# A change to a kernel

A Trainium2 kernel in Tile. Each change is traced through the code before it is run; then its result is given, and at the end why.

## The inputs

From the reference program:

~~~python
D_MODEL = 1024
BATCH = 1
SEQ = 1024
DEPTH = 1
PLE_DIM = 256
HEAD_DIM = 64
DIFF_HEADS = 4
DIFF_QK = 2 * HEAD_DIM
DIFF_V = 2 * HEAD_DIM
DIFF_WIDTH = DIFF_HEADS * DIFF_V
DIL_HEADS = 8
DIL_WIDTH = DIL_HEADS * HEAD_DIM
DIL_PATTERNS = ((128, 1), (512, 4), (2048, 16))
MIX_WIDTH = DIFF_WIDTH + DIL_WIDTH
Q_BLOCK = 128
NORM_EPS = 1e-6
MASK_VALUE = -1e30
IN_SPLIT_SIZES = (
    DIFF_HEADS * DIFF_QK,
    DIFF_HEADS * DIFF_QK,
    DIFF_WIDTH,
    DIL_WIDTH,
    DIL_WIDTH,
    DIL_WIDTH,
    MIX_WIDTH,
)
IN_WIDTH = sum(IN_SPLIT_SIZES)
IN_SPLIT_IDX = tuple(int(v) for v in np.cumsum(IN_SPLIT_SIZES)[:-1])
kernel_name = "hymba_diff_dilated_alibi_ple_encoder"
_drawn_inputs = setup_inputs
def setup_inputs(seed: int = 0) -> dict:
    key = jax.random.key(seed)
    ks = jax.random.split(key, 20)
    f32 = jnp.float32
    def gain(k, n):
        return 1.0 + 0.02 * jax.random.normal(k, (DEPTH, n), f32)
    return {
        "x": jax.random.normal(ks[0], (BATCH, SEQ, D_MODEL), f32),
        "p": jax.random.normal(ks[1], (DEPTH, BATCH, SEQ, PLE_DIM), f32),
        "mix_norm_g": gain(ks[2], D_MODEL),
        "w_in": jax.random.normal(ks[3], (DEPTH, D_MODEL, IN_WIDTH), f32) * D_MODEL ** -0.5,
        "diff_q_norm_g": gain(ks[4], HEAD_DIM),
        "diff_k_norm_g": gain(ks[5], HEAD_DIM),
        "lambda_q1": 0.1 * jax.random.normal(ks[6], (DEPTH, HEAD_DIM), f32),
        "lambda_k1": 0.1 * jax.random.normal(ks[7], (DEPTH, HEAD_DIM), f32),
        "lambda_q2": 0.1 * jax.random.normal(ks[8], (DEPTH, HEAD_DIM), f32),
        "lambda_k2": 0.1 * jax.random.normal(ks[9], (DEPTH, HEAD_DIM), f32),
        "diff_sub_norm_g": gain(ks[10], DIFF_V),
        "dil_q_norm_g": gain(ks[11], HEAD_DIM),
        "dil_k_norm_g": gain(ks[12], HEAD_DIM),
        "w_out": jax.random.normal(ks[13], (DEPTH, MIX_WIDTH, D_MODEL), f32) * MIX_WIDTH ** -0.5,
        "ple_norm_g": gain(ks[14], D_MODEL),
        "w_ple_gate": jax.random.normal(ks[15], (DEPTH, D_MODEL, D_MODEL), f32) * D_MODEL ** -0.5,
        "w_ple_proj": jax.random.normal(ks[16], (DEPTH, PLE_DIM, D_MODEL), f32) * PLE_DIM ** -0.5,
    }
def setup_inputs(seed=0):
    import zlib
    import numpy as np
    out = dict(_drawn_inputs(seed))
    spreads = {}
    factors = {'mix_norm_g': 4.633,
     'diff_q_norm_g': 8.0,
     'diff_k_norm_g': 8.0,
     'lambda_q1': 7.445,
     'lambda_k2': 8.0,
     'diff_sub_norm_g': 24.464,
     'dil_q_norm_g': 8.0,
     'dil_k_norm_g': 8.0,
     'ple_norm_g': 200.0,
     'p': 3.675,
     'w_ple_gate': 5.254,
     'w_ple_proj': 3.681}
    for name, (base, spread) in spreads.items():
        noise = np.random.default_rng([zlib.crc32(name.encode()), seed]).standard_normal(out[name].shape)
        drawn = base * np.exp(spread * noise) if base else spread * noise
        out[name] = __import__('jax').numpy.asarray(drawn.astype(out[name].dtype))
    for name, factor in factors.items():
        out[name] = (out[name] * factor).astype(out[name].dtype)
    return out
~~~

## The kernel

This version passes the check below. Parts that the changes do not touch are left out, as marked.

~~~python
from contextlib import ExitStack
import concourse.bass as bass
import concourse.tile as tile
from concourse import mybir
from concourse.masks import make_identity
from concourse._compat import with_exitstack
F32 = mybir.dt.float32
F32R = mybir.dt.float32r
F16 = mybir.dt.float16
I32 = mybir.dt.int32
AF = mybir.ActivationFunctionType
ALU = mybir.AluOpType
AX = mybir.AxisListType
PSUM = bass.MemoryType.PSUM
DRAM = bass.MemoryType.DRAM
P = 128
S = 1024
D = 1024
NT = 8
# ... lines 20 to 27 left out
Z_ORDER = (0, 1, 4, 5, 6, 7, 2, 3)
# ... lines 29 to 33 left out
MAN3 = 'PAGDS'
MAN2 = "PG"
ENG = {"P": mybir.EngineType.PE, "D": mybir.EngineType.DVE, "A": mybir.EngineType.Activation, "G": mybir.EngineType.Pool, "S": mybir.EngineType.SP}
# ... lines 37 to 42 left out
FOLD_AT = 1
CL_AT = {(1, 3): (0, 1), (0, 0): (2,)}
LAG = 2
# ... lines 46 to 61 stand in the diff
def tile_hybrid_layer(ctx: ExitStack, tc, xT, w_att, w_z, w_o, w_g, w_p, pT, vec, lamv, tdil, tdiff, outT):
    nc = tc.nc
    V, A, G, T = nc.vector, nc.scalar, nc.gpsimd, nc.tensor
    cst = ctx.enter_context(tc.tile_pool(name="cst", bufs=1, reuse_waits="tile"))
    drm = ctx.enter_context(tc.tile_pool(name="drm", bufs=1, space=DRAM))
    small = ctx.enter_context(tc.tile_pool(name="small", bufs=2, reuse_waits="tile"))
# ... lines 68 to 72 left out
    A.activation(warm, ones, AF.Exp)
    vec_sb = cst.tile([P, NVEC], F32, name="vec_sb")
    nc.sync.dma_start(vec_sb, vec)
    qgain = cst.tile([P, 2], F32, name="qgain")
    V.tensor_scalar_mul(qgain[:, 0:1], vec_sb[:, C_BQ : C_BQ + 1], -0.125)
    V.tensor_scalar_mul(qgain[:, 1:2], vec_sb[:, C_DQ : C_DQ + 1], -0.125)
    neglam = cst.tile([P, 1], F32, name="neglam")
    rstd = cst.tile([P, NT], F32, name="rstd")
    r2 = cst.tile([P, NT], F32, name="r2")
    def newton_start(y, a):
        V.tensor_scalar(out=y.bitcast(I32), in0=a.bitcast(I32), scalar1=1, scalar2=None, op0=ALU.arith_shift_right)
        yield
        V.tensor_scalar(out=y.bitcast(I32), in0=y.bitcast(I32), scalar1=-1.0, scalar2=float(0x5F3759DF), op0=ALU.mult, op1=ALU.add)
        yield
    def newton_steps(y, a, tmp, steps=3):
        yield from newton_start(y, a)
        for _ in range(steps):
            V.tensor_tensor(out=tmp, in0=y, in1=y, op=ALU.mult)
            yield
            V.scalar_tensor_tensor(out=tmp, in0=tmp, scalar=-0.5, in1=a, op0=ALU.mult, op1=ALU.mult)
            yield
            V.scalar_tensor_tensor(out=y, in0=tmp, scalar=1.5, in1=y, op0=ALU.add, op1=ALU.mult)
            yield
    def newton(y, a, tmp):
        for _ in newton_steps(y, a, tmp):
            pass
    qk_d = {n: drm.tile([4, P, 2, S], F32, name=f"{n}_d") for n in ("bq", "bk", "dq", "dk")}
    bv_d = drm.tile([S, 8, 128], F32, name="bv_d")
    dv_d = drm.tile([S, 4, 256], F32, name="dv_d")
    zs_d = drm.tile([3, P, S], F32, name="zs_d")
    rs_d = drm.tile([NT, P], F32, name="rs_d")
    st_d = drm.tile([4, 8, S], F32, name="st_d")
    f_d = drm.tile([2, 8, S], F32, name="f_d")
    split_last = {}
    def split(hi, lo, src, engine=None):
        A.copy(hi, src)
        engine = engine or V
        split_last[engine is G] = engine.tensor_sub(lo, src, hi.bitcast(F32)).ins
    def pool(name, bufs=1, **kw):
        return tc.tile_pool(name=name, bufs=bufs, reuse_waits="tile", **kw)
    for side, n in (("left", 40), ("right", 120)):
# ... lines 114 to 123 stand in the diff
            nc.sync.dma_start(q[half].bitcast(F32), qk_d[nq][ft, rows, a, :])
            nc.sync.dma_start(k[half].bitcast(F32), qk_d[nk][ft, rows, :, :])
    def qk_scale(n):
        return {"bq": qgain[:, 0:1], "dq": qgain[:, 1:2], "bk": vec_sb[:, C_BK : C_BK + 1], "dk": vec_sb[:, C_DK : C_DK + 1]}[n]
    def qk_factor(n, ss, g, tiles=range(NT)):
        ts_, m = slice(tiles[0], tiles[-1] + 1), len(tiles)
        name = f"{n}_{tiles[0]}"
        fac = small.tile([P, NT, g], F32, tag="fac", name=f"fac_{name}")
        tmp = small.tile([P, NT, g], F32, tag="factmp", name=f"factmp_{name}")
        ssn = small.tile([P, NT, g], F32, tag="facs", name=f"facs_{name}")
        V.tensor_mul(ssn[:, ts_], ss[:, ts_], r2[:, ts_, None].broadcast_to([P, m, g]))
        V.tensor_scalar(out=ssn[:, ts_], in0=ssn[:, ts_], scalar1=1.0 / 64, scalar2=EPS, op0=ALU.mult, op1=ALU.add)
        newton(fac[:, ts_], ssn[:, ts_], tmp[:, ts_])
        V.tensor_mul(fac[:, ts_], fac[:, ts_], rstd[:, ts_, None].broadcast_to([P, m, g]))
        return fac
    with ExitStack() as pa:
# ... lines 140 to 142 left out
        px = ExitStack()
        xp = px.enter_context(pool("xp"))
        ps_mm = [pa.enter_context(pool(f"ps_mm{n}", n, space=PSUM)) for n in (2, 4)]
        ps_t = pa.enter_context(pool("ps_t1", 2, space=PSUM))
# ... lines 147 to 153 left out
        def w_split(src, name):
            wh = wp.tile([P, 512], F32R, tag="whi", bufs=13, name=f"wh_{name}")
            wl = wp.tile([P, 512], F32R, tag="wlo", bufs=13, name=f"wl_{name}")
# ... lines 157 to 169 left out
        def qk_sums(c, t, raw, ss):
            sq = up.tile([P, 512], F32, tag="sq", bufs=2, name=f"sq_{c}_{t}")
            A.activation(sq, raw, AF.Square)
            V.reduce_sum(ss[:, t, :], sq.rearrange("p (g w) -> p g w", g=8), axis=AX.X)
        def qk_finish(c, raws, ss, tiles):
            n = CH[c]
            gain = qk_scale(n)
            fac = qk_factor(n, ss, 8) if len(tiles) == NT else qk_factor(n, ss, 8, tiles)
            for i, t in enumerate(tiles):
                raw = raws[t]
                rv = raw.rearrange("p (g w) -> p g w", g=8)
                eng1(MU[i]).tensor_mul(rv, rv, fac[:, t, :, None].broadcast_to([P, 8, 64]))
                tp = ps_t.tile([P, 4, P], F32, tag="t", name=f"tp_{n}_{t}")
                for f in range(4):
                    T.transpose(tp[:, f, :], raw[:, f * P : (f + 1) * P], ident)
                hi = cut_tile(f"hi_{n}_{t}").rearrange("p (f t) -> p f t", f=4)
                lo = cut_tile(f"lo_{n}_{t}").rearrange("p (f t) -> p f t", f=4)
                A.activation(hi, tp, AF.Copy, scale=gain)
                V.scalar_tensor_tensor(out=lo, in0=tp, scalar=gain, in1=hi.bitcast(F32), op0=ALU.mult, op1=ALU.subtract)
                for s_, tl in enumerate((hi, lo)):
                    nc.sync.dma_start(qk_d[n][:, :, s_, t * P : (t + 1) * P].rearrange("f p t -> p f t"), tl.bitcast(F32))
        pw = ps_t.tile([P, 4, P], F32, tag="t", name="warm_up")
        for n in range(WARM):
            T.matmul(pw[:, 0, :], ident, ident, start=True, stop=True)
# ... lines 194 to 202 stand in the diff
        for d in range(8):
            g = vec_sb[:, C_G1 + d : C_G1 + d + 1]
            b, a = divmod(d, 2)
            if a == 0:
                wr0[b] = w_raw(0, b)
            for half in range(2):
                x = x_tile(f"x_{d}_{half}")
                hs = slice(512 * half, 512 * half + 512)
                x_load = nc.sync.dma_start(x, xT[d * P : (d + 1) * P, hs])
                if half == 0:
# ... lines 213 to 220 stand in the diff
                    sqx = xp.tile([P, 512], F32, tag="sq", bufs=2, name=f"sqx_{d}_{half}")
                    A.activation(sqx, x, AF.Square)
                    G.tensor_add(acc[:, hs], acc[:, hs], sqx)
            for t in range(NT):
# ... lines 225 to 233 left out
        V.reduce_sum(lsum, lprod, axis=AX.X)
        A.activation(lsum, lsum, AF.Exp)
        V.tensor_sub(neglam, lsum[:, 1:2], lsum[:, 0:1])
        V.tensor_scalar_add(neglam, neglam, -LAM_INIT)
        with tc.high_priority(offset=R_PRI):
            pst = ps_t.tile([P, 4, P], F32, tag="t", name="tp_ms")
            pstf = pst.rearrange("p a b -> p (a b)")
            for t in range(NT):
                T.matmul(pstf[:, t : t + 1], acc[:, t * P : (t + 1) * P], ones, start=True, stop=True)
            ms = small.tile([P, NT], F32, name="ms")
# ... lines 244 to 249 left out
        def rows(c, t, ps, ss):
            raw = rw.tile([P, 512], F32, tag="raw", bufs=14, name=f"raw_{c}_{t}")
# ... lines 252 to 255 left out
        raws = {t: rows(0, t, ps0[t], ss) for t in range(NT)}
# ... lines 257 to 261 left out
        def chunk(c, wr, done):
            ws = [w_split(wr[d // 2][:, d % 2, :], f"{c}_{d}") for d in range(8)]
# ... lines 264 to 287 left out
    with ExitStack() as pb:
# ... lines 289 to 301 left out
        ps_t = pb.enter_context(pool("ps_t2", 2, space=PSUM))
        ps_s = pb.enter_context(pool("ps_s", 2, space=PSUM))
        ps_o = pb.enter_context(pool("ps_o", 2, space=PSUM))
        waiting = []
# ... lines 306 to 315 left out
        def proj():
# ... lines 317 to 335 left out
            def rows_out(c, t, ps, ss, raws):
                g = 2 * c + t // 4
                assert 4 * g + t % 4 < 6 or divmod(4 * g + t % 4 - 6, 4) in turns_done
                raw = ap_.tile([P, 512], F32, tag="raw", bufs=6, name=f"raw2_{c}_{t}")
# ... lines 340 to 345 left out
            def scale(g, ss, raws):
                n, ts_ = ("dq", "dk")[g // 2], slice(4 * (g % 2), 4 * (g % 2) + 4)
# ... lines 348 to 372 left out
                    (V if MU2[t] == "V" else G).tensor_mul(rv, rv, fac[:, t, :, None].broadcast_to([P, 8, 64]))
            def cut(g, p_, fh, tp):
# ... lines 375 to 377 left out
                hi, lo = (aq.tile([P, 2, 256], F32R, tag=f"qk{k}", bufs=2, name=f"{k}2_{g}_{p_}_{fh}") for k in ("hi", "lo"))
# ... lines 379 to 382 left out
            def turned(g, raws):
                for _ in range(TURN_WAIT):
                    yield
                for p_ in range(2):
                    for fh in range(2):
                        tp = ps_t.tile([P, 2, 2, P], F32, tag="t", name=f"tp2_{g}_{p_}_{fh}")
                        for f in range(2):
                            for a in range(2):
                                T.transpose(tp[:, f, a, :], raws[2 * p_ + a][0][:, (2 * fh + f) * P : (2 * fh + f + 1) * P], ident)
# ... lines 392 to 401 left out
            for c in range(3):
                for t in range(8):
                    if c < 2 and t % 4 == 0:
                        ss, raws = small.tile([P, 4, 8], F32, tag="ss", name=f"ss2_{c}_{t}"), []
                    ps = ps_m.tile([P, 512], F32, tag="m", name=f"mm2_{c}_{t}")
# ... lines 407 to 417 stand in the diff
                    if c == 2:
                        waiting.append([OUT_AT, lambda t=t, ps=ps: v_out(t, ps)])
                        continue
                    waiting.append([OUT_AT, lambda c=c, t=t, ps=ps, ss=ss, raws=raws: rows_out(c, t, ps, ss, raws)])
                    waiting.append([SUM_AT, lambda t=t, ss=ss, raws=raws: rows_sum(t, ss, raws)])
                    if t % 4 == 3:
                        waiting.append([SUM_AT + 1, lambda g=2 * c + t // 4, ss=ss, raws=raws: chain.append(scale(g, ss, raws))])
# ... lines 425 to 435 left out
        kn = np_.tile([P, 2, S + 128], F32R, name="kn")
        vn = np_.tile([P, 9, P], F32R, name="vn")
        G.memset(kn[:, :, 0:64].bitcast(F32), 0.0)
        G.memset(kn[:, :, S + 64 : S + 128].bitcast(F32), 0.0)
        G.memset(vn[0:64, 0, :].bitcast(F32), 0.0)
# ... lines 441 to 464 left out
        def classes(h, part):
# ... lines 466 to 469 left out
            else:
                src = kn[:, part - 1, 64 : 64 + S].bitcast(F32).rearrange("p (j r) -> p r j", r=4)
# ... lines 472 to 515 left out
            pl = bp.tile([P, 4, P], F32R, tag="pl", bufs=3, name=f"pl{kind}_{h}_{u}")
# ... lines 517 to 593 left out
        def step(i):
            for f in later.pop(i, ()):
                f()
            if i >= last:
                values(i - LAG)
                filler(FS[2])
                return
            h, kind, u = units[i]
            scores(i + AHEAD)
            filler(FS[0])
            least(i + AHEAD)
            bit(2)
            turn(i)
            if (kind, u) in CL_AT and 0 < h + kind < 8:
                for part in CL_AT[kind, u]:
                    classes(h + kind, part)
            exps(i + AHEAD)
            filler(FS[1])
            turn_lo(i)
            bit(2)
            turn_part()
            values(i - LAG)
            turn_part()
            bit(2)
            filler(FS[2] - i % 2)
            if (kind, u) == (0, 1):
                load_qk(h + 1)
            if kind and u == LAG - 1:
                load_v(h + 1)
            if (kind, u) == (1, 3 - AHEAD + 1):
                load_t(h + 1)
# ... lines 625 to 629 left out
        with tc.manual_schedule(engines={ENG[e] for e in MAN2}):
# ... lines 631 to 636 left out
            for i in range(last + LAG + FOLD_AT + 1):
                step(i)
            filler(10000)
            bit(100)
# ... lines 641 to 649 stand in the diff
        vp = pb.enter_context(pool("vp"))
        zq = pb.enter_context(pool("zq"))
        vdp = pb.enter_context(pool("vdp"))
        zp = pb.enter_context(pool("zp", 2))
        kp = pb.enter_context(pool("kp", side="right"))
        lp = pb.enter_context(pool("lp", side="right"))
# ... lines 656 to 665 stand in the diff
        qs, ks, vd = {}, {}, {}
        def load_q(hd, i):
            qs[hd, i] = t = lp.tile([P, 2, 256], F32R, tag="qs", bufs=4, name=f"qs_{hd}_{i}")
            for a in range(2):
                nc.sync.dma_start(t[64 * a : 64 * a + 64].bitcast(F32), qk_d["dq"][hd, :, a, i * 256 : i * 256 + 256].rearrange("(c p) t -> p c t", c=2))
        def load_khi(hd, a):
            if a == 0:
                ks[hd, "hi"] = (vp if hd % 2 else kp).tile([P, 2, S], F32R, tag=f"kh{hd % 2}", name=f"kh_{hd}")
            nc.sync.dma_start(ks[hd, "hi"][64 * a : 64 * a + 64].bitcast(F32), qk_d["dk"][hd, :, 0, :].rearrange("(c p) t -> p c t", c=2))
        def load_klo(hd, c):
            third = (2 * hd + c) % 3 == 2
            ks[hd, c] = t = (kp2 if third else kp).tile([P, S], F32R, tag="kl", bufs=1 if third else 2, name=f"kl_{hd}_{c}")
# ... lines 678 to 690 left out
            load_vd(0, 1)
            load_q(0, 2)
# ... lines 693 to 699 stand in the diff
                return f_d[0, h : h + 1, half * 512 : half * 512 + 512].broadcast_to([64, 512])
            return f_d[1].rearrange("h t -> (h t)").rearrange("(o r g j) -> o g r j", o=1, r=4, g=8)[:, h, :, half * P : half * P + P].broadcast_to([64, 4, P])
        def y_load(i, half):
            o = []
            for k in range(2):
                ot = zp.tile([P, 512], F32, tag="od", bufs=4, name=f"od{k}_{i}_{half}")
                fb = zp.tile([P, 512], F32, tag="fb", bufs=2, name=f"fb{k}_{i}_{half}")
# ... lines 707 to 710 left out
                for m in range(2):
                    dst = fb[64 * m : 64 * m + 64, :]
# ... lines 713 to 718 stand in the diff
        pending = []
        last_z = {}
        def zpath():
# ... lines 722 to 730 stand in the diff
                    A.copy(ws[m][0], raws[m])
            def split_lo(m):
                if m in raws:
# ... lines 734 to 740 stand in the diff
                V.scalar_tensor_tensor(out=zt, in0=zt, scalar=1.0, in1=ps, op0=ALU.add, op1=ALU.mult)
                if f == 3:
                    last_z[h] = zt
# ... lines 744 to 753 stand in the diff
                if jobs:
                    i, h = jobs.pop(0)
# ... lines 756 to 759 left out
            for m in range(2):
                with tc.high_priority(offset=0 if m else ZW_EARLY):
# ... lines 762 to 775 stand in the diff
                        if (f - 4, h) not in joins:
                            join_in()
                            at = Y_FIRST
# ... lines 779 to 800 stand in the diff
            for a in range(2):
                pt = s_tile([P, P], name=f"pstat_{a}")
                T.transpose(pt, sv[:, a * P : (a + 1) * P], ident)
                row = small.tile([P, P], F32, tag="row", name=f"srow_{a}")
                V.tensor_copy(row, pt)
# ... lines 806 to 845 left out
        heads, es, ph, pl = {}, {}, {}, {}
        def z_part(n):
            for _ in range(n):
                next(zgen, None)
                for p in list(pending):
                    p[0] -= 1
                    if p[0] == 0:
                        pending.remove(p)
                        p[1]()
        def head(hd):
            if hd not in heads:
                heads[hd] = [small.tile([P, 8], F32, tag=f"d{n}", name=f"{n}_{hd}") for n in ("l0", "ssq", "sub")]
            return heads[hd]
        def scores(g, c):
# ... lines 860 to 865 left out
            nm = small.tile([P, 2], F32, tag=f"nm{c}", name=f"nm_{hd}_{i}_{c}")
            for half in range(2):
                ps = s_tile([P, 512], name=f"sd_{hd}_{i}_{c}_{half}")
                hs = slice(half * 512, half * 512 + 512)
# ... lines 870 to 874 left out
        def exps(g, c):
# ... lines 876 to 878 left out
            sp, nm = es[g, c]
# ... lines 880 to 911 left out
        def values(k, b):
# ... lines 913 to 923 left out
            if b == 1:
                if i == 0:
                    heads["a"] = ah.tile([P, S], F32, tag="asb", name=f"asb_{hd}")
# ... lines 927 to 948 left out
        def factors(hd, t0=0, t1=8, E=G):
            l0, ssq, sub = (t[:, t0:t1] for t in heads[hd])
            E.tensor_mul(l0, l0, l0)
            yield
            E.tensor_scalar_mul(l0, l0, 128 * EPS)
            yield
            E.tensor_add(sub, ssq, l0)
            yield
            E.tensor_scalar_mul(sub, sub, 1.0 / 128)
            fac = small.tile([P, 8], F32, tag="dfac", name=f"dfac_{hd}_{t0}")[:, t0:t1]
            tmp = small.tile([P, 8], F32, tag="dtmp", name=f"dtmp_{hd}_{t0}")[:, t0:t1]
            if E is V:
                yield from newton_steps(fac, sub, tmp)
            else:
                for _ in newton_start(fac, sub):
                    pass
                for n in range(3):
                    G.tensor_mul(tmp, fac, fac)
                    yield
                    G.tensor_mul(tmp, tmp, sub)
                    yield
                    G.tensor_scalar(out=tmp, in0=tmp, scalar1=-0.5, scalar2=1.5, op0=ALU.mult, op1=ALU.add)
                    yield
                    G.tensor_mul(fac, fac, tmp)
                    yield
            E.tensor_scalar_mul(fac, fac, 0.5 * (1.0 - LAM_INIT))
            for t in range(t0, t1):
                facs[hd, t] = fac[:, t - t0 : t - t0 + 1]
        def spread_fac(hd, half):
            pt = s_tile([P, 512], name=f"pfac_{hd}_{half}")
            for t in range(4):
                T.transpose(pt[:, t * P : (t + 1) * P], facs[hd, 4 * half + t].broadcast_to([P, P]), ident)
            return pt
        ga = {}
        def y_diff_in(hd, half):
            hs = slice(half * 512, half * 512 + 512)
            at = zp.tile([P, 512], F32, tag="od", bufs=4, name=f"ya_{hd}_{half}")
            zs = zp.tile([P, 512], F32, tag="fb", bufs=2, name=f"yz_{hd}_{half}")
            nc.sync.dma_start(at, a_d[hd, :, hs])
# ... lines 988 to 1002 stand in the diff
                if small_ops and next(small_ops[0], "end") == "end":
                    small_ops.pop(0)
        slot = []
        def fetch(g):
# ... lines 1007 to 1011 left out
            if hd < 3:
                if i in (1, 2):
                    load_khi(hd + 1, i - 1)
                elif i == 3:
                    load_klo(hd + 1, 0)
                elif i == 5:
                    load_vd(hd + 1, 0)
            if hd and i == 2:
                load_vd(hd, 1)
# ... lines 1021 to 1026 stand in the diff
            scores(g + 1, 0)
            bit(BITS)
            z_part(zp_[0])
# ... lines 1030 to 1035 left out
            turn(g - 1, 1)
            if g % 2:
                sums(k - 2)
# ... lines 1039 to 1045 stand in the diff
            bit(BITS)
            if g % 2:
                values(k - 1, 0)
            else:
                values(k - 2, 1)
# ... lines 1051 to 1069 stand in the diff
        nc.sync.dma_start(rb, rs_d.rearrange("(o a) b -> o (a b)", o=1).broadcast_to([P, S]))
        next(merge)
        small_ops.append(merge)
        with tc.high_priority(offset=-ZP_LATE):
            z_part(Z_PRO)
        with tc.manual_schedule(engines={ENG[e] for e in MAN3}):
            scores(0, 0)
# ... lines 1077 to 1113 stand in the diff
            return t[:, 0, :], t[:, 1, :]
        def product(ps, w, x, ds, first, last):
            hi, lo = w
            for d in ds:
                xh, xl = x[d]
# ... lines 1119 to 1150 stand in the diff
                A.activation(acc[:, hs], x1, AF.Square)
            else:
# ... lines 1153 to 1176 stand in the diff
            mst = small.tile([P, NT], F32, name="mst2")
# ... lines 1178 to 1184 stand in the diff
            nc.sync.dma_start(r2_d, row)
            rb2 = ah.tile([P, S], F32, tag="asb", name="rb2")
            nc.sync.dma_start(rb2, r2_d.rearrange("(o a) b -> o (a b)", o=1).broadcast_to([P, S]))
            return rb2
        emb = [{}, {}]
# ... lines 1190 to 1196 stand in the diff
            x1 = stage(f"x1b_{f}_{half}", x1_d[f, :, half * 512 : half * 512 + 512], A)
            gt = x1p.tile([P, 512], F32, tag="x1", bufs=4, name=f"gt_{f}_{half}")
            last = (f, half) == (7, 1)
            for c in range(2 if last else 1):
                cs = slice(c * 256, c * 256 + 256) if last else slice(0, 512)
                hs = slice(half * 512 + cs.start, half * 512 + cs.stop)
                V.tensor_mul(gt[:, cs], ps[:, cs], rb2[:, hs])
                A.activation(gt[:, cs], gt[:, cs], AF.Tanh, scale=0.5)
                V.scalar_tensor_tensor(out=gt[:, cs], in0=gt[:, cs], scalar=1.0, in1=pl[:, cs], op0=ALU.add, op1=ALU.mult)
                V.tensor_add(gt[:, cs], gt[:, cs], x1[:, cs])
                (A if c else nc.sync).dma_start(outT[f * P : (f + 1) * P, hs], gt[:, cs])
        rb2 = None
        for f in range(8):
            w = fixed(w_g, f, "g")
            if f % 4 == 0:
                wpr = ep.tile([P, 4, 2, P], F32, tag="wpr", bufs=1, name=f"wpr_{f}")
                A.dma_start(wpr, w_p[f // 4])
# ... lines 1214 to 1224 stand in the diff
    import numpy as np
    pi = np.arange(P)[:, None]
    c = np.arange(256)[None, :]
    d = np.abs(pi + 64 - c)
    rel = np.abs(pi + 128 - np.arange(384)[None, :])
    mult = (rel <= 64).astype(np.float32) + (rel % 4 == 0)
    tdil = np.zeros((8, P, 1152), np.float32)
    for h in range(8):
# ... lines 1233 to 1237 left out
        tdil[h, :, 768:] = np.where(mult > 0, sl * 4 * rel - np.log(np.maximum(mult, 1.0)), 1e30)
# ... lines 1239 to 1241 left out
def _arrange(inputs):
# ... lines 1243 to 1245 left out
    def blocks(w):
        k, n = w.shape
# ... lines 1248 to 1273 left out
def kernel(**inputs):
# ... lines 1275 to 1281 left out
    for name, a in _arrange(inputs).items():
        a = _np.ascontiguousarray(a)
        arrays[f"in_{name}_dram"] = a
        args.append(nc.dram_tensor(f"in_{name}_dram", a.shape, _mybir.dt.from_np(a.dtype), kind="ExternalInput").ap())
    args.append(nc.dram_tensor("out_0_dram", (D, S), _mybir.dt.float32, kind="ExternalOutput").ap())
# ... lines 1287 to 1290 left out
~~~

## The check

Each version is built for the chip and then run in the instruction-level simulator with its race detector on. The run must end, and the outputs must be finite and agree with the reference within bounds. A version can fail by a data race, a semaphore race, a deadlock, NaN or inf, wrong values, a read of memory that it has not written, or a refusal by the build. The simulator fills memory that was never written with NaN and refuses most reads of bytes that still belong to an earlier tile. Tile gives a tile its slot at its first write; tiles of one tag take their slots in the order in which the code first writes them, while other ready work may be reordered; a deadlock over slots is found when the kernel is built.

## Change 1, to the kernel above

~~~diff
--- before.py
+++ after.py
@@ -46,16 +46,18 @@
 AHEAD = 2
 FS = (1, 4, 3)
 FILL0 = 55
-G_MAN = 36
 BITS = 2
-Y_IN = {22: (0, 0), 23: (0, 1), 24: (1, 0), 25: (1, 1), 30: (2, 0), 31: (2, 1)}
+Y_IN = {22: (0, 0), 23: (0, 1), 24: (1, 0), 25: (1, 1), 29: (2, 0), 30: (2, 1)}
 ZW_AT = 13
-Y_AT = (2, 7, 12)
-Y_FIRST = (10, 14, 20)
-GATE_AT = 10
-GATE_Y = 12
+Y_AT = (5, 9, 21)
+Y_FIRST = (11, 15, 21)
+JOIN_AT = 20
+GATE_AT = 8
+GATE_Y = 5
 ZS_AT = 3
-YS_AT = 4
+YS_AT = 3
+SPLIT_Y = 3
+ZT = ((6, 8), (4, 8), (6, 8), (6, 10), (6, 40))
 C_G1, C_G2, C_BQ, C_BK, C_DQ, C_DK, C_SUB = 0, 8, 16, 17, 18, 19, 20
 NVEC = 21
 @with_exitstack
@@ -114,10 +116,12 @@
         pad = ctx.enter_context(pool(f"pad_{side}", side=side)).tile([P, n], F32, name=f"pad_{side}")
         G.memset(pad[:, 0:1], 0.0)
     stats = cst.tile([P, 4, 64], F32, name="stats")
-    st_h = ExitStack()
-    hpool = st_h.enter_context(pool("hpool"))
-    h_hi = hpool.tile([P, 8, S], F32R, name="h_hi")
-    h_lo = hpool.tile([P, 8, S], F32R, name="h_lo")
+    hpool = ctx.enter_context(pool("hpool"))
+    def h_tile(name):
+        return hpool.tile([P, S], F32R, tag="h", bufs=16, name=name)
+    h_hi, h_lo = {}, {}
+    for d in range(8):
+        h_hi[d], h_lo[d] = h_tile(f"h_hi_{d}"), h_tile(f"h_lo_{d}")
     def load_parts(q, k, nq, nk, ft, rows):
         for a in range(2):
             half = slice(64 * a, 64 * a + 64)
@@ -194,9 +198,9 @@
         def mm(ps, t, d, w):
             ts_ = slice(t * P, (t + 1) * P)
             wh, wl = w
-            T.matmul(ps, h_hi[:, d, ts_], wh, start=(d == 0), stop=False)
-            T.matmul(ps, h_hi[:, d, ts_], wl, start=False, stop=False)
-            T.matmul(ps, h_lo[:, d, ts_], wh, start=False, stop=(d == 7))
+            T.matmul(ps, h_hi[d][:, ts_], wh, start=(d == 0), stop=False)
+            T.matmul(ps, h_hi[d][:, ts_], wl, start=False, stop=False)
+            T.matmul(ps, h_lo[d][:, ts_], wh, start=False, stop=(d == 7))
         ps0 = [ps_mm[t > 1].tile([P, 512], F32, tag="mm", name=f"mm_0_{t}") for t in range(6)]
         ps0 += [ps_t.tile([P, 512], F32, tag="t", name=f"mm_0_{t}") for t in (6, 7)]
         wr0 = {}
@@ -213,8 +217,8 @@
                     with tc.issue_after(x_load.ins):
                         nc.sync.dma_start(wr0[b][:, a, :], w_att[d * P : (d + 1) * P, 0:512])
                     w = w_split(wr0[b][:, a, :], f"0_{d}")
-                A.activation(h_hi[:, d, hs], x, AF.Copy, scale=g)
-                V.scalar_tensor_tensor(out=h_lo[:, d, hs], in0=x, scalar=g, in1=h_hi[:, d, hs].bitcast(F32), op0=ALU.mult, op1=ALU.subtract)
+                A.activation(h_hi[d][:, hs], x, AF.Copy, scale=g)
+                V.scalar_tensor_tensor(out=h_lo[d][:, hs], in0=x, scalar=g, in1=h_hi[d][:, hs].bitcast(F32), op0=ALU.mult, op1=ALU.subtract)
                 if d == 0:
                     A.activation(acc[:, hs], x, AF.Square)
                 else:
@@ -407,11 +411,11 @@
                     for d in range(8):
                         ts_ = slice(t * P, (t + 1) * P)
                         wh, wl = ws[c, d]
-                        T.matmul(ps, h_hi[:, d, ts_], wh, start=(d == 0), stop=False)
+                        T.matmul(ps, h_hi[d][:, ts_], wh, start=(d == 0), stop=False)
                         yield
-                        T.matmul(ps, h_hi[:, d, ts_], wl, start=False, stop=False)
+                        T.matmul(ps, h_hi[d][:, ts_], wl, start=False, stop=False)
                         yield
-                        T.matmul(ps, h_lo[:, d, ts_], wh, start=False, stop=(d == 7))
+                        T.matmul(ps, h_lo[d][:, ts_], wh, start=False, stop=(d == 7))
                         if t == 7 and c < 2:
                             waiting.append([SPLIT_AT, lambda c=c, d=d: split_w(c + 1, d)])
                         yield
@@ -641,9 +645,14 @@
             while turns:
                 turn_part()
     a_d = drm.tile([3, P, S], F32, name="a_d")
-    yd_d = drm.tile([7, P, S], F32, name="yd_d")
-    st_a = ctx.enter_context(ExitStack())
-    ah = st_a.enter_context(pool("ah", side="right"))
+    yd_d = drm.tile([6, 2, P, 2, 512], F32, name="yd_d")
+    ah = ctx.enter_context(pool("ah", side="right"))
+    ps_z = ctx.enter_context(pool("ps_z", 2, space=PSUM))
+    ps_t = ctx.enter_context(pool("ps_t3", 2, space=PSUM))
+    ps_s = [ctx.enter_context(pool("ps_s3", 2, space=PSUM)), ctx.enter_context(pool("ps_s4", 1, space=PSUM))]
+    ps_o = ctx.enter_context(pool("ps_o3", 1, space=PSUM))
+    y = [{}, {}]
+    held, wo = {}, {}
     with ExitStack() as pb:
         zr = pb.enter_context(pool("zr"))
         zw = [pb.enter_context(pool("zw0")), pb.enter_context(pool("zw1"))]
@@ -656,10 +665,6 @@
         kp2 = pb.enter_context(pool("kp2", side="right"))
         xp = pb.enter_context(pool("edp", side="right"))
         bp = pb.enter_context(pool("cp", side="right"))
-        ps_z = pb.enter_context(pool("ps_z", 2, space=PSUM))
-        ps_t = pb.enter_context(pool("ps_t3", 2, space=PSUM))
-        ps_s = [pb.enter_context(pool("ps_s3", 2, space=PSUM)), pb.enter_context(pool("ps_s4", 1, space=PSUM))]
-        ps_o = pb.enter_context(pool("ps_o3", 1, space=PSUM))
         td = lp.tile([P, 2048], F16, tag="td", bufs=1, name="td")[:, 0:1920]
         with tc.high_priority(offset=LD_EARLY):
             nc.sync.dma_start(td, tdiff)
@@ -693,7 +698,7 @@
         ring = [0]
         def s_tile(shape, name):
             ring[0] += 1
-            return ps_s[ring[0] % 3 == 0].tile(shape, F32, tag="s", name=name)
+            return ps_s[ring[0] % 3 == 0 or len(ring) > 1].tile(shape, F32, tag="s", name=name)
         rb = zq.tile([P, S], F32, tag="rb", bufs=1, name="rb")
         def f_row(k, h, half):
             if k == 0:
@@ -713,6 +718,18 @@
                     nc.sync.dma_start(dst if k == 0 else dst.rearrange("p (r j) -> p r j", r=4), f_row(k, 2 * i + m, half))
                 o.append((ot, fb))
             return o
+        def y_out(i, half, y, other):
+            hi, lo = other.bitcast(F32R), y.bitcast(F32R)
+            A.copy(hi, y)
+            V.tensor_sub(lo, y, hi.bitcast(F32))
+            for s_, t in enumerate((other, y)):
+                pending.append([YS_AT, lambda s_=s_, t=t: nc.sync.dma_start(yd_d[i, half][:, s_, :], t)])
+        def y_tile(i, half):
+            t = h_tile(f"y_{i}_{half}").rearrange("p (a t) -> p a t", a=2)
+            y[half][i] = t[:, 0, :], t[:, 1, :]
+            return t
+        def y_in(i, half):
+            nc.sync.dma_start(y_tile(i, half).bitcast(F32), yd_d[i, half])
         def y_join(o):
             ov = o[0][0].rearrange("p (j r) -> p r j", r=4)
             return [lambda t=t: G.tensor_mul(t[0], t[0], t[1]) for t in o] + [lambda: G.tensor_add(ov, ov, o[1][0].rearrange("p (r j) -> p r j", r=4))]
@@ -722,9 +739,9 @@
             raws, ws = {}, {}
             def load_w(m):
                 n, half = divmod(m, 2)
-                if n < len(Z_ORDER):
+                if n < 10:
                     raws[m] = zr.tile([P, 4, P], F32, tag="zraw", bufs=2, name=f"zraw_{m}")
-                    nc.sync.dma_start(raws[m], w_z[Z_ORDER[n]][:, 4 * half : 4 * half + 4])
+                    nc.sync.dma_start(raws[m], (w_z[Z_ORDER[n]] if n < 8 else w_o[n - 8])[:, 4 * half : 4 * half + 4])
             def split_hi(m):
                 if m in raws:
                     ws[m] = [zw[m % 3 > 0].tile([P, 4, P], F32R, tag="zw", bufs=4 if m % 3 else 2, name=f"z{k}_{m}") for k in ("hi", "lo")]
@@ -734,7 +751,7 @@
                     hi, lo = ws[m]
                     G.tensor_sub(lo, raws.pop(m), hi.bitcast(F32))
                     load_w(m + 2)
-            def gate(f, h, ps, y):
+            def gate(f, h, ps, o):
                 hs = slice(h * 512, h * 512 + 512)
                 zt = zq.tile([P, 512], F32, tag="zt", bufs=2, name=f"zt_{f}_{h}")
                 A.activation(zt, ps, AF.Tanh, scale=0.5)
@@ -744,10 +761,10 @@
                 elif f < 4:
                     pending.append([ZS_AT, lambda: nc.sync.dma_start(zs_d[f, :, hs], zt)])
                 else:
-                    pending.append([GATE_Y, lambda: gate_y(f, hs, zt, y)])
-            def gate_y(f, hs, zt, y):
-                G.tensor_mul(y, y, zt)
-                pending.append([YS_AT, lambda: nc.sync.dma_start(yd_d[f - 4, :, hs], y)])
+                    pending.append([GATE_Y, lambda: gate_y(f, h, zt, o)])
+            def gate_y(f, h, zt, o):
+                G.tensor_mul(o[0][0], o[0][0], zt)
+                pending.append([SPLIT_Y, lambda: y_out(f - 4, h, o[0][0], o[1][0])])
             jobs = [(f - 4, h) for f in Z_ORDER if f >= 4 for h in range(2)]
             joins = {}
             def join_in():
@@ -762,14 +779,28 @@
                     split_hi(m)
                     split_lo(m)
             yield
-            for n, f in enumerate(Z_ORDER):
+            def weights_at(m, at):
+                pending.append([at, lambda: split_hi(m)])
+                pending.append([at + 4, lambda: split_lo(m)])
+            def z_products(n, h, ps, ds):
+                hs = slice(h * 512, h * 512 + 512)
+                for d in ds:
+                    hi, lo = (w[:, d % 4, :] for w in ws[2 * n + d // 4])
+                    T.matmul(ps, hi, h_hi[d][:, hs], start=(d == 0), stop=False)
+                    yield
+                    T.matmul(ps, hi, h_lo[d][:, hs], start=False, stop=False)
+                    yield
+                    T.matmul(ps, lo, h_hi[d][:, hs], start=False, stop=(d == 7))
+                    if d < ds[-1]:
+                        yield
+            def z_done(n, f, h, ps, o):
+                V.tensor_mul(ps, ps, rb[:, h * 512 : h * 512 + 512])
+                pending.append([GATE_AT if n < 7 else 3, lambda: gate(f, h, ps, o)])
+            for n, f in enumerate(Z_ORDER[:7]):
                 for h in range(2):
-                    m = 2 * n + 2 + h
-                    for at, piece in ((ZW_AT, lambda m=m: split_hi(m)), (ZW_AT + 4, lambda m=m: split_lo(m))):
-                        pending.append([at, piece])
+                    weights_at(2 * n + 2 + h, ZW_AT)
                     ps = ps_z.tile([P, 512], F32, tag="z", name=f"psz_{f}_{h}")
-                    hs = slice(h * 512, h * 512 + 512)
-                    y = None
+                    o = None
                     if f >= 4:
                         for _ in merge:
                             pass
@@ -779,22 +810,51 @@
                         else:
                             at = Y_AT
                         o = joins.pop((f - 4, h))
-                        y = o[0][0]
                         for a_, piece in zip(at, y_join(o)):
                             pending.append([a_, piece])
-                        pending.append([at[2] + 1, join_in])
-                    for d in range(8):
-                        hi, lo = (w[:, d % 4, :] for w in ws[2 * n + d // 4])
-                        T.matmul(ps, hi, h_hi[:, d, hs], start=(d == 0), stop=False)
+                        pending.append([JOIN_AT, join_in])
+                    yield from z_products(n, h, ps, range(8))
+                    z_done(n, f, h, ps, o)
+                    yield
+            n, f = 7, Z_ORDER[7]
+            ps = [ps_z.tile([P, 512], F32, tag="z", name=f"psz_{f}_{h}") for h in range(2)]
+            for h in range(2):
+                weights_at(16 + h, 13 + 13 * h)
+            for b in range(2):
+                for h in range(2):
+                    yield from z_products(n, h, ps[h], range(4 * b, 4 * b + 4))
+                    if b:
+                        z_done(n, f, h, ps[h], None)
+                    yield
+                for k in range(8 if b == 0 else 4):
+                    pending.append([1 + k, lambda i=4 * b + k // 2, h=k % 2: y_in(i, h)])
+            ring.append(0)
+            for f in range(2):
+                for half in range(2):
+                    held[f, half] = (ps_s[0] if f else ps_z).tile([P, 512], F32, tag="s" if f else "z", name=f"pso_{f}_{half}")
+                if f == 0:
+                    for h in range(2):
+                        weights_at(18 + h, 3 + 23 * h)
+                wo[f] = [ws[16 + 2 * f + b] for b in range(2)]
+                for ds in (range(4), range(4, 6)):
+                    for half in range(2):
+                        for d in ds:
+                            for _ in out_products(f, half, d):
+                                yield
+            for f in range(2):
+                for half in range(2):
+                    for _ in out_products(f, half, 6):
                         yield
-                        T.matmul(ps, hi, h_lo[:, d, hs], start=False, stop=False)
-                        yield
-                        T.matmul(ps, lo, h_hi[:, d, hs], start=False, stop=(d == 7))
-                        if d < 7:
-                            yield
-                    V.tensor_mul(ps, ps, rb[:, hs])
-                    pending.append([GATE_AT if n < 7 or h == 0 else 3, lambda f=f, h=h, ps=ps, y=y: gate(f, h, ps, y)])
-                    yield
+        def out_products(f, half, d):
+            hi, lo = (w[:, d % 4, :] for w in wo[f][d // 4])
+            xh, xl = y[half][d]
+            ps = held[f, half]
+            T.matmul(ps, hi, xh, start=(d == 0), stop=False)
+            yield
+            T.matmul(ps, hi, xl, start=False, stop=False)
+            yield
+            T.matmul(ps, lo, xh, start=False, stop=(d == 7))
+            yield
         TAGS = ("ss", "fac", "facs", "factmp")
         def merge_dil():
             sv = stats.rearrange("p a c -> p (a c)")
@@ -988,15 +1048,21 @@
             nc.sync.dma_start(zs, zs_d[hd, :, hs])
             ga[hd, half] = at, zs
         def y_diff(hd, half):
-            hs = slice(half * 512, half * 512 + 512)
-            at, zs = ga.pop((hd, half))
+            at, zs = ga[hd, half]
             V.scalar_tensor_tensor(out=at, in0=spread_fac(hd, half), scalar=vec_sb[:, C_SUB : C_SUB + 1], in1=at, op0=ALU.mult, op1=ALU.mult)
             G.tensor_mul(at, at, zs)
-            pending.append([YS_AT, lambda: nc.sync.dma_start(yd_d[4 + hd, :, hs], at)])
+            if hd < 2:
+                pending.append([SPLIT_Y, lambda: y_out(4 + hd, half, at, zs)])
+        def y_split(i, half, src):
+            y_tile(i, half)
+            hi, lo = y[half][i]
+            A.copy(hi, src)
+            V.tensor_sub(lo, src, hi.bitcast(F32))
         def y_last(half):
             hs = slice(half * 512, half * 512 + 512)
-            y = heads["a"][:, hs]
-            V.scalar_tensor_tensor(out=y, in0=spread_fac(3, half), scalar=vec_sb[:, C_SUB : C_SUB + 1], in1=y, op0=ALU.mult, op1=ALU.mult)
+            t = heads["a"][:, hs]
+            V.scalar_tensor_tensor(out=t, in0=spread_fac(3, half), scalar=vec_sb[:, C_SUB : C_SUB + 1], in1=t, op0=ALU.mult, op1=ALU.mult)
+            y_split(7, half, t)
         small_ops = []
         def bit(n=1):
             for _ in range(n):
@@ -1021,6 +1087,8 @@
         def step(g):
             k = g // 2
             zp_ = ZP[0], ZP[1] + (g % 3 == 0)
+            if g >= 31:
+                zp_ = ZT[g - 31]
             for f in slot:
                 f()
             slot.clear()
@@ -1039,7 +1107,10 @@
                 if g in (11, 19, 27):
                     small_ops.append(factors((g - 11) // 8))
                 elif g == 31:
-                    small_ops.append(factors(3, 0, 4))
+                    small_ops.append(factors(3, 0, 4, V))
+                elif g == 35:
+                    for _ in factors(3, 4, 8, V):
+                        pass
             scores(g + 1, 1)
             turn_lo(g - 1, 0)
             turn_lo(g - 1, 1)
@@ -1051,19 +1122,18 @@
             bit(BITS)
             if g < 32:
                 fetch(g)
+            z_part(zp_[1])
             if g in Y_IN:
                 y_diff_in(*Y_IN[g])
-            z_part(zp_[1])
             if g - 1 in Y_IN:
                 y_diff(*Y_IN[g - 1])
-            if g == 34:
+            if g in (32, 33):
+                y_split(6, g - 32, ga[2, g - 32][0])
+            if g == 33:
                 bit(100)
                 G.tensor_mul(heads["a"][:, 0:512], heads["a"][:, 0:512], last_z[0])
+            if g == 34:
                 y_last(0)
-            if g == 35:
-                for _ in factors(3, 4, 8, V):
-                    pass
-                y_last(1)
             bit(BITS)
             exps(g + 1, 1)
         next(zgen)
@@ -1077,37 +1147,40 @@
             exps(0, 0)
             scores(0, 1)
             exps(0, 1)
-            for g in range(G_MAN):
+            for g in range(36):
                 step(g)
-        for g in range(G_MAN, 36):
-            step(g)
-        z_part(1000)
-    st_h.close()
+            z_part(1000)
     x1_d = drm.tile([8, P, S], F32, name="x1_d")
     r2_d = drm.tile([NT, P], F32, name="r2_d")
     with ExitStack() as pc:
-        yp = [pc.enter_context(pool("yp0"))]
-        inp = pc.enter_context(pool("inp"))
-        yp.append(pc.enter_context(pool("yp1")))
+        hp = [None, pc.enter_context(pool("hp1"))]
+        hp[0] = pc.enter_context(pool("hp0"))
         st = pc.enter_context(pool("st"))
         sqp = pc.enter_context(pool("sqp"))
         x1p = pc.enter_context(pool("x1p"))
-        hp = [pc.enter_context(pool("hp0"))]
+        inp = pc.enter_context(pool("inp"))
         wq = pc.enter_context(pool("wq", side="right"))
-        hp.append(pc.enter_context(pool("hp1")))
         ep = pc.enter_context(pool("ep", side="right"))
-        ps_p = pc.enter_context(pool("ps_p", 2, space=PSUM))
-        ps_c = pc.enter_context(pool("ps_c", 6, space=PSUM))
+        cycle = [0]
+        def c_tile(name):
+            cycle[0] += 1
+            i = cycle[0] % 6
+            return (ps_s[1], ps_o, ps_z, ps_z, ps_s[0], ps_s[0])[i - 1].tile([P, 512], F32, tag="sozzss"[i - 1], name=name)
+        def p_tile(shape, name):
+            return ps_t.tile(shape, F32, tag="t", name=name)
         def stage(name, src, q=nc.sync):
             t = inp.tile([P, 512], F32, tag="in", bufs=8, name=name)
             q.dma_start(t, src)
             return t
-        def fixed(src, f, nm):
+        def raw_in(src, f, nm):
             raw = wq.tile([P, 8, P], F32, tag="raw", bufs=2, name=f"wr_{nm}_{f}")
             nc.sync.dma_start(raw, src[f])
+            return raw
+        def fixed(src, f, nm, raw=None, engine=None):
+            raw = raw or raw_in(src, f, nm)
             hi = wq.tile([P, 8, P], F32R, tag="hi", bufs=2, name=f"wh_{nm}_{f}")
             lo = wq.tile([P, 8, P], F32R, tag="lo", bufs=2, name=f"wl_{nm}_{f}")
-            split(hi, lo, raw)
+            split(hi, lo, raw, engine)
             return hi, lo
         def pair(p, tag, bufs, name):
             t = p.tile([P, 2, 512], F32R, tag=tag, bufs=bufs, name=f"{tag}_{name}")
@@ -1119,32 +1192,20 @@
                 T.matmul(ps, hi[:, d, :], xh, start=(d == first), stop=False)
                 T.matmul(ps, hi[:, d, :], xl, start=False, stop=False)
                 T.matmul(ps, lo[:, d, :], xh, start=False, stop=(d == last))
-        y = [{}, {}]
-        def y_in(i, half):
-            t = stage(f"yd{i}_{half}", yd_d[i, :, half * 512 : half * 512 + 512])
-            y[half][i] = pair(yp[i > 3], "y", 8, f"{i}_{half}")
-            split(*y[half][i], t)
-        wo = {0: fixed(w_o, 0, "o")}
-        for i in range(4):
-            for half in range(2):
-                y_in(i, half)
-        wo[1] = fixed(w_o, 1, "o")
-        for i in range(4, 7):
-            for half in range(2):
-                y_in(i, half)
-        for half in range(2):
-            y[half][7] = pair(yp[1], "y", 8, f"7_{half}")
-            split(*y[half][7], heads["a"][:, half * 512 : half * 512 + 512])
         h = [{}, {}]
         acc = st.tile([P, S], F32, name="acc2")
+        xins = {}
+        def x_in(f, half):
+            xins[f, half] = stage(f"xin_{f}_{half}", xT[f * P : (f + 1) * P, half * 512 : half * 512 + 512])
         def out_x1(f, half, ps):
             hs = slice(half * 512, half * 512 + 512)
-            xin = stage(f"xin_{f}_{half}", xT[f * P : (f + 1) * P, hs])
+            if (f, half) not in xins:
+                x_in(f, half)
             x1 = x1p.tile([P, 512], F32, tag="x1", bufs=4, name=f"x1_{f}_{half}")
-            V.tensor_add(x1, ps, xin)
+            V.tensor_add(x1, ps, xins[f, half])
             nc.sync.dma_start(x1_d[f, :, hs], x1)
             g = vec_sb[:, C_G2 + f : C_G2 + f + 1]
-            h[half][f] = hi, lo = pair(hp[f > 0], "h", 14 if f else 2, f"{f}_{half}")
+            h[half][f] = hi, lo = pair(hp[f > 1], "h", 12 if f > 1 else 4, f"{f}_{half}")
             A.activation(hi, x1, AF.Copy, scale=g)
             V.scalar_tensor_tensor(out=lo, in0=x1, scalar=g, in1=hi.bitcast(F32), op0=ALU.mult, op1=ALU.subtract)
             if f == 0:
@@ -1153,24 +1214,29 @@
                 sq = sqp.tile([P, 512], F32, tag="sq2", bufs=2, name=f"sq2_{f}_{half}")
                 A.activation(sq, x1, AF.Square)
                 G.tensor_add(acc[:, hs], acc[:, hs], sq)
-        held = {}
-        for f in range(2):
+        with tc.manual_schedule(engines={ENG[e] for e in MAN3}):
+            raws = {f: raw_in(w_o, f, "o") for f in (2, 3)}
             for half in range(2):
-                held[f, half] = (ps_c if f else ps_p).tile([P, 512], F32, tag="c" if f else "p", name=f"pso_{f}_{half}")
-                product(held[f, half], wo[f], y[half], range(7), 0, 7)
-        for f in range(8):
-            if f > 1:
-                wo[f] = fixed(w_o, f, "o")
+                for f in range(2):
+                    x_in(f, half)
+            ws = {2: fixed(w_o, 2, "o", raws[2], G)}
             for half in range(2):
-                if f < 2:
-                    ps = held[f, half]
-                    product(ps, wo[f], y[half], (7,), 0, 7)
-                else:
-                    ps = ps_c.tile([P, 512], F32, tag="c", name=f"pso_{f}_{half}")
-                    product(ps, wo[f], y[half], range(8), 0, 7)
+                if half:
+                    y_last(1)
+                    ws[3] = fixed(w_o, 3, "o", raws[3], G)
+                for f in range(2):
+                    for _ in out_products(f, half, 7):
+                        pass
+                    out_x1(f, half, held[f, half])
+        for f in range(2, 8):
+            if f not in ws:
+                ws[f] = fixed(w_o, f, "o")
+            for half in range(2):
+                ps = c_tile(f"pso_{f}_{half}")
+                product(ps, ws[f], y[half], range(8), 0, 7)
                 out_x1(f, half, ps)
         def norm2():
-            pm = ps_p.tile([P, NT], F32, tag="p", name="pm2")
+            pm = p_tile([P, NT], "pm2")
             for t in range(NT):
                 T.matmul(pm[:, t : t + 1], acc[:, t * P : (t + 1) * P], ones, start=True, stop=True)
             ms = small.tile([P, NT], F32, name="ms2")
@@ -1178,7 +1244,7 @@
             rs2 = small.tile([P, NT], F32, name="rs2")
             V.tensor_scalar(out=ms, in0=pm, scalar1=1.0 / D, scalar2=EPS, op0=ALU.mult, op1=ALU.add)
             newton(rs2, ms, mst)
-            pt = ps_p.tile([NT, P], F32, tag="p", name="pm3")
+            pt = p_tile([NT, P], "pm3")
             T.transpose(pt, rs2, ident)
             row = small.tile([P, P], F32, tag="row", name="rrow2")[0:NT, :]
             V.tensor_copy(row, pt)
@@ -1190,7 +1256,8 @@
         for half in range(2):
             for a in range(2):
                 t = stage(f"p_{half}_{a}", pT[a * P : (a + 1) * P, half * 512 : half * 512 + 512], A)
-                emb[half][a] = hi, lo = pair(yp[0], "y", 8, f"p{half}_{a}")
+                tw = h_tile(f"emb_{half}_{a}").rearrange("p (a t) -> p a t", a=2)
+                emb[half][a] = hi, lo = tw[:, 0, :], tw[:, 1, :]
                 A.mul(hi, t, 0.5)
                 V.scalar_tensor_tensor(out=lo, in0=t, scalar=0.5, in1=hi.bitcast(F32), op0=ALU.mult, op1=ALU.subtract)
         def out_gate(f, half, ps, pl):
@@ -1214,11 +1281,11 @@
                 wph, wpl = (ep.tile([P, 4, 2, P], F32R, tag=f"wp{k}", bufs=1, name=f"wp{k}_{f}") for k in ("hi", "lo"))
                 split(wph, wpl, wpr)
             for half in range(2):
-                ps = ps_c.tile([P, 512], F32, tag="c", name=f"psg_{f}_{half}")
+                ps = c_tile(f"psg_{f}_{half}")
                 product(ps, w, h[half], range(8), 0, 7)
                 if rb2 is None:
                     rb2 = norm2()
-                pl = ps_p.tile([P, 512], F32, tag="p", name=f"psp_{f}_{half}")
+                pl = p_tile([P, 512], f"psp_{f}_{half}")
                 product(pl, (wph[:, f % 4], wpl[:, f % 4]), emb[half], range(2), 0, 1)
                 out_gate(f, half, ps, pl)
 def _tables():
~~~

### Trace

1. The hunks, in order.
 - Constants: `G_MAN` goes; `Y_IN`, `Y_AT`, `JOIN_AT`, `GATE_*`, `SPLIT_Y` and `ZT` retime the z path.
 - `h_hi`/`h_lo` become 16 tiles [P, S], tag "h", `bufs=16`, in a pool held to the end; `mm` and the normalisation index `[d]`.
 - `yd_d` becomes [6, 2, P, 2, 512], holding hi/lo pairs. The PSUM pools z(2), t(2), s(2+1), o(1) move to `ctx`; `y`, `held`, `wo` move outward.
 - `s_tile` uses only `ps_s[1]` after `ring.append(0)`. New: `y_out`, `y_tile`, `y_in`, `y_split`.
 - `zpath` loads `w_o[0..1]`, interleaves the last z block and runs out products for d 0..6.
 - `step` moves `z_part(zp_[1])` ahead of `y_diff_in`, and moves the factors and `y_last`.
 - The last phase drops its PSUM and y pools, adds `c_tile`/`p_tile`, reorders `hp`, and puts `emb` in "h".

2. Space. The "h" tag is 16 × 4 KiB = 64 KiB, equal to the old two tiles. In the last phase the old y pools (64 KiB) vanish and hpool (64 KiB) stays. hp goes from 8+56 to 16+48 KiB. There is no growth. PSUM is 2+2+2+1+1 = 8 banks, with no other pools later. `c_tile` uses tags s, o, z, z, s, s. The tag of the unseen `ps_o` tiles is left out; z and s match printed lines.

3. Ticks of `z_part`. Each tick runs `next(zgen)` and then decrements a copy of `pending`. An item added inside the generator with count a fires at t0+a−1; one added by a fired item starts a tick later. A block (n,h) has 24 matmuls at t0..t0+23. `GATE_AT`=8 fires at t0+30, gate_y at +35, `y_out` at +38 and the store at +41.

4. Does "od" (4 slots, two per join) block? `JOIN_AT`=20 fires at t0+19, so job j+1 loads then. Its slots come from job j−1, stored at (t0−24)+41 = t0+17, ahead of the load on SP. This closes. "fb" is read by the joins at t0+4 and t0+8 (t0+10 and t0+14 for the first job, with `Y_FIRST`), before the next load at t0+19.

5. Does `y_out` overwrite live data? `other` is `o[1][0]`, last read by the join add at t0+20; the copy is at +38. `V.tensor_sub(lo, y, hi...)` runs in place on y after A has copied it. Both stores read F32 views. For the differential heads 0 and 1, `at` and `zs` serve the same way, and `zs` was last read by `G.tensor_mul(at, at, zs)`.

6. "fb" with `zs`: (0,0) loads at g=22 and (1,0) at g=24 needs its slot. `y_diff(0,0)` at g=23 queues 3+3 ticks; step 24 runs both z parts before `y_diff_in`. `ZP` is left out, but six ticks are few against the work: the z path alone has 384 matmuls over about 32 steps, so roughly twelve a step. The moved `z_part(zp_[1])` line closes this.

7. "od" at g=22: job n=5,h=0 (t0=240) stores at 281; n=5,h=1 (t0=264) stores at 305. The loads at g=22 and g=23 need the first pair, g=24 the second. At about 12.3 ticks a step, step 22 ends near 283 and step 24 near 308. The margin is small and `ZP`/`Z_PRO` are left out; a slower rate would put the load before its releasing store on SP, a deadlock. The ZT totals (14, 12, 14, 16, 46) from about 382 end near 484, past the 468 ticks the generator has, which agrees with that rate. Open, but consistent.

8. Weights. m=16 takes the zw1 slots of m=13, finished at 336, and splits after 349. m=17 takes those of 14, read until 359; its split falls near 361. m=18 (zw0) takes those of 15, read until 383, splitting at 386. m=19 takes those of 16, read by `out_products` until 408; its split falls near 409. `wo[1]` is formed at 420, when `ws[19]` exists.

9. Slots of "h". h tiles are first written hi_0, lo_0, ... hi_7, lo_7. `y_in` 0..3 (eight tiles) starts at 360, after the d 0..3 matmuls of both halves. `y_in` 4..5 comes at 384, after d 4..7. `y_split(6, ·)` at g=32, 33 (about 408) follows those, so PE has no later reader of the needed slots. `out_products` looks up `y[half][4]` at 408 and `y[half][6]` at 456; both entries exist. The `yd_d` rows for i 0..5 were stored before: 305 for the joins, about g=26 for heads 0 and 1.

10. PSUM. `held[0, ·]` takes ps_z slots after the tanh gates of n=7, fired 3 ticks after each half; the second falls near 386 and `held[0,1]` first writes at 396. `held[1, ·]` enters ps_s[0] at 420 (about g=33), after the score tiles; the last score call is for group 31, at g=30. `ring.append(0)` lands at about 384, at the end of g=30 after the last score call, so paired score tiles do not meet the single slot. Each held group has its own bank and starts at d=0, so no `start` clears another's bits, as the Trainium skill's PSUM page warns.

11. Head 3. `last_z[0]` is set near 374, before its use at g=33. factors(3,0,4) runs after sums(13) at g=31 and is drained at the latest by `bit(100)` at g=33, before `y_last(0)`. factors(3,4,8) follows sums(15) at g=35; `y_last(1)` comes later. The product of the second half with `last_z[1]` is in lines left out, as it was before. `V` replaces `G` on SBUF operands, which is legal.

12. Reads after pool exit: `out_products(f, half, 7)` reads `ws[17]`, `ws[19]` from zw1, whose `pb` has closed. Which pool covers those bytes? `hp1` is opened first, 48 KiB, over zr (4 KiB), zw0 (4) and zw1 (8). Its tiles are written only for f > 1, after all four d=7 products in code. `hp[0]`, written between those products, lies above 48 KiB. Releases depend on all accessors, so writers wait. Whether the builder objects to a tile outliving its pool is not shown; the Trainium skill does not say.

13. Last phase order: PE does the d=7 products of half 0, then the transposes of `y_last(1)`, then half 1. DVE does out_x1 of half 0, then `y_last(1)`. No cycle appears. `x_in` holds 4 of 8 "in" slots. `ws[3]` uses the second raw/hi/lo slots. hp0 needs four tiles and has four; hp1 needs twelve and has twelve. `emb` takes "h" slots of y tiles after their last reads at f=7, and all producers of that release come earlier.

14. Weighing: every slot hand-over closes by printed counts, given a rate near twelve ticks a step. The riskiest access is the d=7 read of `wo` after `pb` closes, closed by `hp = [None, pc.enter_context(pool("hp1"))]`. The residual risks are a slot deadlock through unseen `ZP`, then a builder refusal of that late read. The forecast is a pass.

Verdict before the run: it passes the check (chance of passing: 72 in 100).

### Result

The version passed the check.

## Why change 1 passed

A near version deadlocked:

~~~text
DeadlockException: Deadlock detected!
Tile yz_1_0_7028 (needed by I-7030, InstDMACopy from kernel.py::1048) is waiting for a slot of tag 'fb' of pool 'zp' (bufs=2); all of that tag's slots are held by yz_0_0_6850, yz_0_1_6944.
Tile sd_3_4_0_0_7238 (needed by I-7239, InstMatmult from kernel.py::930) is waiting for a slot of tag 's' of pool 'ps_s3' (bufs=2); all of that tag's slots are held by pfac_1_1_7225, sd_3_3_1_0_7190.
If the tiles on a line above must be live at the same time, raise bufs= for their tag or give some of them another tag.
  line 1354, in kernel: with _tile.TileContext(nc, schedule_with_timeline_sim=True) as tc:
~~~

From that version to this one:

~~~diff
--- before.py
+++ after.py
@@ -1123,7 +1123,7 @@
             if g < 32:
                 fetch(g)
+            z_part(zp_[1])
             if g in Y_IN:
                 y_diff_in(*Y_IN[g])
-            z_part(zp_[1])
             if g - 1 in Y_IN:
                 y_diff(*Y_IN[g - 1])
@@ -1206,5 +1206,5 @@
             nc.sync.dma_start(x1_d[f, :, hs], x1)
             g = vec_sb[:, C_G2 + f : C_G2 + f + 1]
-            h[half][f] = hi, lo = pair(hp[f > 0], "h", 14 if f else 2, f"{f}_{half}")
+            h[half][f] = hi, lo = pair(hp[f > 1], "h", 12 if f > 1 else 4, f"{f}_{half}")
             A.activation(hi, x1, AF.Copy, scale=g)
             V.scalar_tensor_tensor(out=lo, in0=x1, scalar=g, in1=hi.bitcast(F32), op0=ALU.mult, op1=ALU.subtract)
~~~

The rule, shown by the message and the code: a manually ordered SP queue cannot issue a load that needs a tag slot ahead of the store that frees it. "fb" has `bufs=2`. The change makes `zs` the second buffer of `y_out`, so its slot stays held until `nc.sync.dma_start(yd_d[i, half][:, s_, :], t)`. That store comes `SPLIT_Y` + `YS_AT` = 6 ticks after `y_diff`. `yz_1_0` needs the slot of `yz_0_0`, whose `y_diff` runs in step 23.

In the near version only `z_part(zp_[0])` of step 24 lies between them, and the load waits with `yz_0_0` and `yz_0_1` holding both slots. The moved `z_part(zp_[1])` puts the whole step's ticks before the load; `ZP` is not printed, but the pass shows that they suffice. The `ps_s3` line of the message is likely a consequence: `pfac_1_1` waits on data behind the stuck load.

The other differing line, `hp[f > 1]`, keeps the f = 1 tiles out of `hp1`, which lies over the `zw1` weights still read by half 1's d=7 products. With `hp[f > 0]`, DVE could wait there ahead of `y_last(1)`; not run separately.

On a chip. No chip run of this version is shown, and a pass in the simulator leaves that open.

The trace in hindsight. The forecast was right. Step 6 decided it: six ticks, closed by the moved `z_part` line, exactly the near version's failure; step 12 closed the second risk, the `hp1` overlay.

Step 8 is false in "splits after 349": `weights_at(16, 13)` is queued at tick 336 and fires at 348, with the low part at 352. The slots of m=13 were last read at 335, so the conclusion holds. Step 10's "fired 3 ticks after each half" is off by one under step 3's own rule: the n=7 gates fire two ticks after the last matmuls at 371 and 383, that is at 373 and 385, still before `held[0,0]` and `held[0,1]` are first written at 384 and 396.

Steps 6 and 7 rest on a guessed rate, since `ZP` is left out. The result settles step 7's "Open, but consistent" for "od", and step 12's doubt about reading `wo` after its pool closed: the builder accepts it.

To carry over. When a change makes a loaded buffer also the source of a delayed store, count the ticks to that store against the next load of its tag on the same manually ordered queue. When a tile is read after its pool closes, check which later tiles overlay it and what their writers block.
